# A change to a kernel

A Trainium2 kernel in Tile. Each change is traced through the code before it is run; then its result is given, and at the end why.

## The inputs

From the reference program:

~~~python
D_MODEL = 1024
BATCH = 1
SEQ = 512
DEPTH = 2
GRID_W = 64
CTX_LEN = 256
N_MIXERS = 2
N_CONV_LAYERS = (DEPTH + 1) // 2
N_ATTN_LAYERS = DEPTH // 2
CONV_WIDTH = 31
HEAD_DIM = 64
N_HEADS = D_MODEL // HEAD_DIM
N_KV_HEADS = N_HEADS // 4
GQA_GROUP = N_HEADS // N_KV_HEADS
QKV_DIM = (N_HEADS + 2 * N_KV_HEADS) * HEAD_DIM
WINDOW = 128
BLOCK = 128
ROPE_BASE = 10000.0
D_FF = 2816
FFN_CONV_WIDTH = 3
EPS = 1e-6
NEG = -1e30
DEPTH_2 = 1
MIX_WIDTH = D_MODEL
ATTN_HEADS = 6
ATTN_KV_HEADS = 2
ATTN_GROUP = ATTN_HEADS // ATTN_KV_HEADS
ATTN_WIDTH = ATTN_HEADS * HEAD_DIM
ATTN_KV_WIDTH = ATTN_KV_HEADS * HEAD_DIM
BLOCK_Q = 128
N_BUCKETS = 32
MAX_EXACT = N_BUCKETS // 2
MAX_DISTANCE = WINDOW
RWKV_HEADS = 6
RWKV_HEAD_DIM = 64
RWKV_WIDTH = RWKV_HEADS * RWKV_HEAD_DIM
D_DECAY_LORA = 32
D_AAA_LORA = 32
D_MV_LORA = 16
D_GATE_LORA = 64
RWKV_SHIFT_COLS = 3 * RWKV_WIDTH + D_DECAY_LORA + D_AAA_LORA + D_GATE_LORA
MEM_TOKENS = 256
MEM_HEADS = 4
CONV_WIDTH_2 = 3
def setup_inputs(seed=0):
    out = dict(first_inputs(seed))
    for name, value in second_inputs(seed + 1).items():
        if name != "x":
            out[name + "_2"] = value
    return out
def setup_inputs(seed=0):
    import zlib
    import numpy as np
    out = dict(_drawn_inputs(seed))
    spreads = {}
    factors = {'norm1_g': 3.09,
     'conv_b_pw1': 8.0,
     'conv_b_dw': 4.605,
     'conv_ln_g': 2.749,
     'conv_ln_b': 7.936,
     'conv_b_pw2': 4.519,
     'attn_sink': 64.0,
     'ffn_b_dw': 4.151,
     'attn_q_norm_2': 5.678,
     'attn_k_norm_2': 5.225,
     'attn_sinks_2': 41.488,
     'rwkv_w2_2': 8.394,
     'rwkv_k_k_2': 26.946,
     'rwkv_ln_b_2': 33.91,
     'mem_norm_g_2': 6.989,
     'mem_q_norm_2': 8.0,
     'mem_k_norm_2': 8.0,
     'conv_b_2': 11.91,
     'rel_bias_2': 4.381,
     'rwkv_a2_2': 3.026,
     'rwkv_k_a_2': 4.545,
     'rwkv_ln_w_2': 6.387,
     'ffn_norm_g_2': 2.743}
    for name, (base, spread) in spreads.items():
        noise = np.random.default_rng([zlib.crc32(name.encode()), seed]).standard_normal(out[name].shape)
        drawn = base * np.exp(spread * noise) if base else spread * noise
        out[name] = jnp.asarray(drawn.astype(out[name].dtype))
    for name, factor in factors.items():
        out[name] = (out[name] * factor).astype(out[name].dtype)
    return out
~~~

## The kernel

This version passes the check below. Parts that the changes do not touch are left out, as marked.

~~~python
import math
from contextlib import ExitStack, contextmanager
import numpy as np
import concourse.bass as bass
import concourse.tile as tile
from concourse import mybir
F32 = mybir.dt.float32
F32R = mybir.dt.float32r
AF = mybir.ActivationFunctionType
ALU = mybir.AluOpType
AX = mybir.AxisListType
PSUM = bass.MemoryType.PSUM
D = 1024
KT = D // 128
SEQ = 512
# ... lines 16 to 40 left out
def build(tc, ins, out, stop=None, dbg=None):
# ... lines 42 to 44 left out
def _build(ctx, tc, ins, out, stop, dbg):
    nc = tc.nc
    pe, act, dve, pool, sp = nc.tensor, nc.scalar, nc.vector, nc.gpsimd, nc.sync
# ... lines 48 to 72 left out
    def ps(cols=512, tag="mm", parts=128):
        n = cur.turn.get(tag, 0)
        cur.turn[tag] = n + 1
        p, bufs = cur.tags[tag][n % len(cur.tags[tag])]
        return p.tile([parts, cols], F32, tag=tag, bufs=bufs, name=tag)
    def wk(cols, tag, bufs=1, dt=F32, parts=128, first=False):
        p, bufs = cur.sm, cur.bufs.get(tag, bufs)
        if cur.st and tag in ("cv", "u"):
            n = cur.turn.get(tag, 0)
            cur.turn[tag] = n + 1
            p, bufs = (cur.st, 2) if first or n % bufs < 2 else (p, bufs - 2)
        return p.tile([parts, cols], dt, tag=tag, bufs=bufs, name=tag)
# ... lines 85 to 87 left out
    sp.dma_start(out=vec, in_=ins["vecs"])
    ident = cst.tile([128, 128], F32, name="ident")
    sp.dma_start(out=ident, in_=ins["ident"])
# ... lines 91 to 99 left out
    def load_unit(src, u, cols=2048):
        raw = cur.wp.tile([128, 2048], F32, tag="raw", bufs=cur.raw, name="raw")
        sp.dma_start(out=raw[:, :cols], in_=src[u][:, :cols])
        return raw
    def split_w(raw, h, p=None):
# ... lines 105 to 109 left out
        hi = p.tile([128, 1024], F32R, tag="wh", bufs=n, name="wh")
        lo = p.tile([128, 1024], F32R, tag="wl", bufs=n, name="wl")
# ... lines 112 to 114 left out
    def first_up(wup):
        cur.nw, cur.early_w = 0, True
        raw = cur.wa.tile([128, 1024], F32, tag="raw", bufs=1, name="raw")
        sp.dma_start(out=raw, in_=wup[0][:, 0:1024])
        return split_w(raw, 0, cur.wa)
    def mm3(pieces, w, xs, first, last, mcol):
        whi, wlo = w
        xhi, xlo = xs
        c = slice(mcol, mcol + 128)
        for p, s in pieces:
            pe.matmul(p, whi[:, c], xhi[:, s], start=first, stop=False)
        for p, s in pieces:
            pe.matmul(p, whi[:, c], xlo[:, s], start=False, stop=False)
        for p, s in pieces:
            pe.matmul(p, wlo[:, c], xhi[:, s], start=False, stop=last)
# ... lines 130 to 132 left out
    def stats_R(tiles, T, pre=None):
        nt = T // 128
        S = None
        for k, row in enumerate(tiles):
            with early(k):
# ... lines 138 to 142 left out
                if S is None:
                    S = q
                else:
                    S2 = wk(T + 6, "u", 3, first=True)
                    dve.tensor_tensor(out=S2[:, :T], in0=S[:, :T], in1=q[:, :T], op=ALU.add)
                    S = S2
        pc = ps(nt, tag="aux")
# ... lines 150 to 152 left out
    def rstd_from(pc, nt, scale=1.0 / D, eps=eps_t):
# ... lines 154 to 160 left out
            pb = ps(n * 128, tag="aux")
# ... lines 162 to 164 left out
    def rms_R(tiles, T, R=None):
        pc, nt = stats_R(tiles, T)
# ... lines 167 to 173 left out
    def ffn(first, h, X, R, wup, wdn, fw, fb, T, shifted, g2, finish=None, CH=2, hook=None):
# ... lines 175 to 222 left out
        def up(j):
            cur.early_w = j < FT - 2
            if j:
                raw = load_unit(wup, j)
                ca = conv_in(j, split_w(raw, 0))
            else:
                ca = conv_in(j, first)
                raw = cur.wp.tile([128, 2048], F32, tag="raw", bufs=cur.raw, name="raw")
# ... lines 231 to 238 left out
        def down(fs):
# ... lines 240 to 245 left out
            for m in range(KT):
# ... lines 247 to 251 left out
                for i, (p, _) in enumerate(pieces):
                    hs = h[m][i]
# ... lines 254 to 288 left out
    def new_X(T=TOK + 2):
# ... lines 290 to 295 left out
        sp.dma_start(out=t, in_=ins["ada1"][cb, kp])
        return t
    def ada_pe(u, scp):
        g, k = divmod(u, KT)
        if k == 0:
            cur.ada = ps(512, tag="aux")
# ... lines 302 to 307 left out
        row = wk(512, "arow", 1)
        act.copy(out=row, in_=p)
        pc = ps(512, tag="aux")
# ... lines 311 to 316 left out
    def ada_dve(i, units):
        for cb in range(12):
            both = cb < 4
# ... lines 320 to 331 left out
            pc = ps(8, tag="aux")
# ... lines 333 to 342 left out
    def shift_cols(X, i, chunk, n=2):
# ... lines 344 to 352 left out
    NPE = (4, 4, 4, 4, 4, 4, 4, 5)
    ORD = (8, 'x', 9, 10, 'q', 11)
    LAT, CT = slice(0, SEQ), slice(SEQ, TOK)
    cur.raw, cur.w = 3, 3
# ... lines 357 to 360 left out
    with sub("a_x", "xp"), sub("a_w", "wp"), sub("a_s", "sm"):
# ... lines 362 to 372 left out
        S = None
        for k in range(KT):
# ... lines 375 to 377 left out
            if S is None:
                S = q
            else:
                S2 = wk(AW, "accp", 2)[:, 0:TOK]
                dve.tensor_tensor(out=S2, in0=S, in1=q, op=ALU.add)
                S = S2
        pc = ps(6)
# ... lines 385 to 401 left out
        X = new_X(TOK)
# ... lines 403 to 421 left out
        shifts, parts = {}, {}
        dwt = wk(512, "dwt")
        sp.dma_start(out=dwt, in_=ins["dwt"])
# ... lines 425 to 430 left out
        def pw1(j):
# ... lines 432 to 439 left out
            else:
                pC2 = pC
                raw = load_unit(ins["pw1"], j)
# ... lines 443 to 482 left out
        def dwconv(j, dg, which=(0, 1)):
            n, S, acc = NPE[j], shifts[j], parts[j]
# ... lines 485 to 501 left out
                p = ps(a.stop - a.start, tag="aux")
# ... lines 503 to 506 left out
        def sums(j, which=(0, 1), sq=None):
# ... lines 508 to 530 left out
        def norm_stats(i):
# ... lines 532 to 536 left out
            pt = ps(64 * n)
# ... lines 538 to 566 left out
        X = new_X(TOK)
        tiles = [(ps(512), ps(256)) for _ in range(3)]
# ... lines 569 to 583 left out
        for i, s in enumerate((LAT, CT)):
            for k in range(KT):
# ... lines 586 to 588 left out
                if i == 0 or k < 4:
                    for w, t in zip(ws2, tiles):
                        mm3([(t[i], s)], w, X[k], k == 0, k == KT - 1, k * 128)
        for w, t in zip(ws2, tiles):
            for k in range(4, KT):
                mm3([(t[1], CT)], w, X[k], False, k == KT - 1, k * 128)
# ... lines 595 to 599 left out
        for m in range(3, KT):
            t = (ps(512), ps(256))
            w, = pw2_weights((m,))
            for k in range(KT):
                mm3([(t[0], LAT), (t[1], CT)], w, X[k], k == 0, k == KT - 1, k * 128)
# ... lines 605 to 609 left out
    with sub("b_x", "xp", "right"), sub("b_a", "wa", "right"), sub("b_t", "st", "right"), sub("b_s", "sm", "right"), sub("b_g", "gt"), sub("b_w", "wp"):
        X = new_X()
        with early(0):
            shift_cols(X, 0, 3)
            gp = gain("gp20", "n2g0", 0, 4)
            first = first_up(ins["up0"])
# ... lines 616 to 621 left out
        def hook(j):
            for _ in range(48 * (j + 1) // (FT - 1) - 48 * j // (FT - 1)):
                next(steps, None)
        ffn(first, h, X, R, ins["up0"], ins["dn0"], "f0_w", "f0_b", TOK, True, [mod[0][:, 40:48, q] for q in range(2)], hook=hook)
        for _ in steps:
# ... lines 627 to 634 left out
    cur.raw, cur.w, cur.early_w = 2, 2, False
# ... lines 636 to 660 left out
    sp.dma_start(out=rope, in_=ins["rope"])
    mask = wk(640 + 512, "mask")
    sp.dma_start(out=mask, in_=ins["mask1"])
# ... lines 664 to 666 left out
    def proj(w, u):
# ... lines 668 to 675 left out
        act.copy(out=s2, in_=pa[:, 0:2])
        for n, (p, _, s) in enumerate(pieces):
            o = slice(256 * n, 256 * n + 256)
            dve.tensor_tensor(out=u[:, o], in0=p[:, 2:258] if n == 0 else p, in1=R[:, o], op=ALU.mult)
        for n, s in enumerate((slice(0, 512), slice(512, 768))):
            act.activation(out=u[:, s], in_=u[:, s], func=AF.Identity, bias=s2[:, n : n + 1])
    def rotate(u, sw):
        for b in range(4):
            sp.dma_start(out=sw[32 * b : 32 * b + 32], in_=u[32 * (b ^ 1) : 32 * (b ^ 1) + 32, :512])
# ... lines 685 to 689 left out
    def key_value(m):
        if m % 2 == 0:
            cur.raw2 = load_unit(ins["qkv"], m // 2)
        u = crk(TOK + 6, "u")[:, :TOK]
        proj(split_w(cur.raw2, m % 2), u)
        if m < 10:
            rotate(u, crk(TOK + 2, "cv")[:, :512])
            for i in range(2):
                g, r, o = 2 * (m - 8) + i, slice(64 * i, 64 * i + 64), slice(64 - 64 * i, 128 - 64 * i)
                act.activation(out=kh[g][r], in_=u[r], func=AF.Copy)
                dve.tensor_tensor(out=kl[g][r], in0=u[r], in1=kh[g][r], op=ALU.subtract)
                sp.dma_start(out=kh[g][o].bitcast(F32), in_=kh[g][r].bitcast(F32))
                sp.dma_start(out=kl[g][o].bitcast(F32), in_=kl[g][r].bitcast(F32))
        else:
            g = slice(2 * (m - 10), 2 * (m - 10) + 2)
            for t0, n in ((0, 4), (4, 2)):
                pt = ps(n * 128, tag="aux")
                for t in range(n):
                    pe.transpose(pt[:, t * 128 : (t + 1) * 128], u[:, (t0 + t) * 128 : (t0 + t + 1) * 128], ident)
                act.copy(out=va[:, t0 : t0 + n, g], in_=pt.rearrange("p (t g d) -> p t g d", t=n, g=2))
    def normed():
        for k in range(KT):
# ... lines 712 to 715 left out
            dve.scalar_tensor_tensor(out=XQ[k][1], in0=t, scalar=s, in1=XQ[k][0].bitcast(F32), op0=ALU.add, op1=ALU.subtract)
# ... lines 717 to 720 left out
    SBUF, PBUF = 8, 4
# ... lines 722 to 726 left out
    def queries(g):
        raw = load_unit(ins["qkv"], g)
        for j in range(2):
            u = cq.tile([128, 512], F32, tag="qu", bufs=2, name="qu")
            p = ps(512)
            gemm_up([(p, slice(0, 512))], split_w(raw, j), XQ)
            act.mul(out=u, in_=p, mul=-0.125)
            rotate(u, cq.tile([128, 512], F32, tag="sw", bufs=1, name="sw"))
            lo = cq.tile([128, 512], F32R, tag="ql", bufs=2, name="ql")
            q = [qp[g % 2].tile([128, 512], F32R, tag="qs", bufs=4, name="qs") for i in range(2)]
            for i in range(2):
                r = slice(64 * i, 64 * i + 64)
                act.activation(out=q[i][r], in_=u[r], func=AF.Copy)
            for i in range(2):
                r = slice(64 * i, 64 * i + 64)
                dve.tensor_tensor(out=lo[r], in0=u[r], in1=q[i][r], op=ALU.subtract)
                sp.dma_start(out=q[i][64 - 64 * i : 128 - 64 * i].bitcast(F32), in_=lo[r].bitcast(F32))
# ... lines 744 to 753 left out
    with sub("c_b", "oa"), sub("c_a", "sm", "right"), banks("c_p1", mm=1), banks("c_p2", sc=2), banks("c_p0", po=1), banks("c_p3", aux=2):
        qp[1] = cur.sm
        def attend(g, b):
# ... lines 757 to 763 left out
            for i in range(4):
# ... lines 765 to 772 left out
                P.append(s)
# ... lines 774 to 778 left out
            for i in range(4):
                pool.tensor_tensor(out=P[i][:, :W], in0=P[i][:, :W], in1=l4[:, i : i + 1].to_broadcast([128, W]), op=ALU.mult)
            po = ps(256, tag="po")
            keys = blocks + [4, 5]
            for n, t in enumerate(keys):
                pt = ps(512, tag="aux")
                for i in range(4):
                    pe.transpose(pt[:, i * 128 : (i + 1) * 128], P[i // 2 + i % 2 * 2][:, n * 128 : (n + 1) * 128], ident)
                p = wk(512, "p", 3)
                act.copy(out=p, in_=pt)
# ... lines 789 to 794 left out
            act.activation(out=oh, in_=o, func=AF.Copy)
            dve.tensor_tensor(out=ol, in0=o, in1=oh, op=ALU.subtract)
        def wo(g, cols=512, tags=("mm",)):
            raw = load_unit(ins["wo"], g)
            ws = [split_w(raw, 0), split_w(raw, 1)]
            for c0 in range(0, 512, cols):
                for m in range(KT):
                    t = tags[m % len(tags)]
                    p = (ps(512) if t == "mm" else ps(1024, tag="sc"))[:, 0:cols]
                    for i in range(2):
                        mm3([(p, slice(c0, c0 + cols))], ws[i], [x[:, i] for x in ob[g]], i == 0, i == 1, m * 128)
                    dve.scalar_tensor_tensor(out=hl[m][:, c0 : c0 + cols], in0=p, scalar=mod[1][:, 16 + m, 0:1], in1=hl[m][:, c0 : c0 + cols], op0=ALU.mult, op1=ALU.add)
                    cur.done[m] = tc.cur_priority
        for g in range(4):
            for b in range(4):
# ... lines 810 to 812 left out
                if (g, b) in WOP:
                    with tc.issue_after(cur.mark.ins) if WOI else ExitStack():
# ... lines 815 to 824 left out
    sp.dma_start(out=blk2, in_=ins["blk2"])
    def head_sums(pc, tiles, T):
        nt = T // 128
        for i, t in enumerate(tiles):
            q = wk(T + 2, "cv", 3)
            act.activation(out=q[:, :T], in_=t, func=AF.Square)
            for b in range(nt):
                c = (i * nt + b) * 2
                pe.matmul(pc[:, c : c + 2], q[:, b * 128 : (b + 1) * 128], blk2, start=True, stop=True)
    def head_bcast(r, i, T):
        nt = T // 128
        x = wk(T + 6, "u", 3)
        dve.tensor_copy(out=x[:, :T].rearrange("p (c d) -> p c d", d=64), in_=r[:, 2 * nt * i : 2 * nt * (i + 1)].unsqueeze(2).to_broadcast([128, 2 * nt, 64]))
        pb = ps(T, tag="aux")
        for b in range(nt):
            pe.transpose(pb[:, b * 128 : (b + 1) * 128], x[:, b * 128 : (b + 1) * 128], ident)
        return pb
    def head_norm(tiles, T, gains):
        n = 2 * len(tiles) * (T // 128)
        pc = ps(n, tag="aux")
        head_sums(pc, tiles, T)
        r = wk(48, "hr", 2)
        act.activation(out=r[:, :n], in_=pc, func=AF.Sqrt, scale=1.0 / 64, bias=eps_t)
        dve.reciprocal(out=r[:, :n], in_=r[:, :n])
        for i, t in enumerate(tiles):
            pb = head_bcast(r, i, T)
            dve.scalar_tensor_tensor(out=t, in0=pb, scalar=gains[i], in1=t, op0=ALU.mult, op1=ALU.mult)
    def stack_q(src, e, dst):
        r, o = slice(64 * e, 64 * e + 64), slice(64 - 64 * e, 128 - 64 * e)
        act.activation(out=dst[r], in_=src[r], func=AF.Copy)
        dve.tensor_tensor(out=dst[o], in0=src[r], in1=dst[r], op=ALU.subtract)
    def double_k(src, e, hi, lo):
        r = slice(64 * e, 64 * e + 64)
        for o in (slice(0, 64), slice(64, 128)):
            act.activation(out=hi[o], in_=src[r], func=AF.Copy)
        for o in (slice(0, 64), slice(64, 128)):
            dve.tensor_tensor(out=lo[o], in0=src[r], in1=hi[r], op=ALU.subtract)
    def token_v(src, nt, dst):
        pt = ps(nt * 128, tag="aux")
        for t in range(nt):
            pe.transpose(pt[:, t * 128 : (t + 1) * 128], src[:, t * 128 : (t + 1) * 128], ident)
        act.copy(out=dst, in_=pt.rearrange("p (t g d) -> p t g d", t=nt, g=2))
    hl1 = [[t] for t in hl]
    mkp = ctx.enter_context(ExitStack())
    mkv = mkp.enter_context(tc.tile_pool(name="mkv", bufs=1, side="right", reuse_waits="tile"))
# ... lines 870 to 873 left out
    cur.raw, cur.w = 3, 4
    with (sub("d_a", "wa"), sub("d_x", "xp"), sub("d_s", "sm"), sub("d_m", "mem"), sub("d_g", "gt"), sub("d_w", "wp"),
          banks("d_p2", aux=2), banks("d_p1", mm=3), banks("d_p0", mm=3)):
        X = new_X(SEQ + 2)
        with early(0):
            shift_cols(X, 1, 3, 1)
            gp = gain("gp21", "n2g1", 1, 4, 1)
            first = first_up(ins["up1"])
# ... lines 882 to 885 left out
        def memory():
            old, cur.sm = cur.sm, cur.mem
            mt = [wk(256, f"mt{k}") for k in range(KT)]
            for k in range(KT):
                sp.dma_start(out=mt[k], in_=ins["memT"][k])
# ... lines 891 to 893 left out
            pc, nt = stats_R([[t] for t in mt], 256)
            r = rstd_from(pc, nt)
            RM = wk(256, "RM")
            bcast_tokens(r, nt, RM)
            for m in range(4):
                if m % 2 == 0:
                    raw = load_unit(ins["mkv"], m // 2)
                p = ps(256)
                gemm_up([(p, slice(0, 256))], split_w(raw, m % 2), XM)
# ... lines 903 to 911 left out
        ffn(first, hl1, X, R, ins["up1"], ins["dn1"], "f1_w", "f1_b", SEQ, True, [mod[1][:, 40:48, 0]], hook=lambda j: memory() if j == MEMJ else None)
# ... lines 913 to 925 left out
    att.enter_context(banks("e_p2", aux=2))
    att.enter_context(banks("e_p1", sc=2, po=1, tr=1))
    cur.raw, cur.w, cur.early_w = 2, 2, False
    def tm(cols, tag, bufs, dt=F32):
        return mixp.tile([128, cols], dt, tag=tag, bufs=bufs, name=tag)
    def wa(cols, tag, bufs=1, dt=F32, parts=128):
        return cur.am.tile([parts, cols], dt, tag=tag, bufs=bufs, name=tag)
# ... lines 933 to 938 left out
    for i, n in enumerate(("qn", "mqn")):
# ... lines 940 to 942 left out
    sp.dma_start(out=oneh, in_=ins["onehot"])
    rb = wa(6, "rb", parts=33)
    dve.memset(rb[32:33], -1e30)
    sp.dma_start(out=rb[0:32], in_=ins["rel_bias"])
    scr = ctx.enter_context(tc.tile_pool(name="scr", bufs=1, space=bass.MemoryType.DRAM)).tile([128, 6 * 384], F32, name="scr")
    def relative_bias():
        for hh in range(6):
            pb = ps(384, tag=("po", "tr")[hh % 2])
            pe.matmul(pb, rb[:, hh : hh + 1].to_broadcast([33, 128]), oneh, start=True, stop=True)
            wide = tm(512, ("bt", "kt")[hh % 2], 1)[:, 0:384]
            act.copy(out=wide, in_=pb)
            sp.dma_start(out=scr[:, hh * 384 : (hh + 1) * 384], in_=wide)
        skew = bass.AP(tensor=scr.tensor, offset=scr.offset + 127, ap=[[6 * 384 - 1, 128], [384, 6], [1, 256]])
        sp.dma_start(out=bias, in_=skew)
    def soft_tail(P, l4, W):
        dve.reciprocal(out=l4[:, : len(P)], in_=l4[:, : len(P)])
        for i, s in enumerate(P):
            pool.tensor_tensor(out=s, in0=s, in1=l4[:, i : i + 1].to_broadcast([128, W]), op=ALU.mult)
        return P
    def soft_sink(qts, kt, masks, sinks, sink4, W):
# ... lines 963 to 965 left out
        for i in range(n):
# ... lines 967 to 973 left out
            P.append(s)
        dve.tensor_tensor(out=e4[:, :n], in0=sink4, in1=m4[:, :n], op=ALU.subtract)
# ... lines 976 to 978 left out
    def soft_plain(q, hi, lo):
        m4, n4, l4 = wa(4, "m4", 3), wa(4, "n4", 3), wa(4, "l4", 3)
        P = []
        for b0 in (0, 2):
            sc = ps(512, tag="sc")
            for b in range(2):
                qb, o = q[:, (b0 + b) * 128 : (b0 + b + 1) * 128], sc[:, b * 256 : (b + 1) * 256]
                pe.matmul(o, qb, hi, start=True, stop=False)
                pe.matmul(o, qb, lo, start=False, stop=True)
            dve.tensor_reduce(out=m4[:, b0 : b0 + 2], in_=sc.rearrange("p (b j) -> p b j", b=2), axis=AX.X, op=ALU.max)
            dve.tensor_scalar(out=n4[:, b0 : b0 + 2], in0=m4[:, b0 : b0 + 2], scalar1=-1.0, scalar2=None, op0=ALU.mult)
            for b in range(2):
                s = wa(256, "s", SBUF)
                act.activation(out=s, in_=sc[:, b * 256 : (b + 1) * 256], func=AF.Exp, bias=n4[:, b0 + b : b0 + b + 1], accum_out=l4[:, b0 + b : b0 + b + 1])
                P.append(s)
        return soft_tail(P, l4, 256)
    def transposed(P, j):
        n = 128 * len(P)
        pt = ps(n, tag="tr")
        for i, x in enumerate(P):
            pe.transpose(pt[:, i * 128 : (i + 1) * 128], x[:, j * 128 : (j + 1) * 128], ident)
        t = wa(512, "p", PBUF)[:, :n]
        act.copy(out=t, in_=pt)
        return t
    def memory_attention(i):
# ... lines 1004 to 1009 left out
        act.copy(out=oa[3 + i], in_=po)
    def sliding_attention(b):
# ... lines 1012 to 1015 left out
        for g in range(2):
            hs = [3 * g + i for i in range(3)]
            P += soft_sink([qa[x][:, c] for x in hs], (kah[g][:, k0 : k0 + W], kal[g][:, k0 : k0 + W]), [bias[:, x, 256 - W :] for x in hs], [V("sink2", x) for x in hs], V("sink2", 3 * g, 3), W)
# ... lines 1019 to 1021 left out
        for g, parts in ((0, ((0, slice(0, 256)), (1, slice(0, 128)))), (1, ((1, slice(128, 384)), (0, slice(256, 384))))):
            for j in range(nt):
                for e, s in parts:
                    pe.matmul(po[64 * e : 64 * e + 64, s], vaa[:, k0 // 128 + j, g], p[j][e][:, s], start=j == 0, stop=j == nt - 1)
        for i in range(3):
            act.copy(out=oa[i][:, c], in_=po[:, i * 128 : (i + 1) * 128])
    E05 = float(np.exp(np.float32(-0.5)))
# ... lines 1029 to 1032 left out
    def v4(x):
        return x.rearrange("p (t c) -> p t c", t=4)
    def prep(i):
        o = B()
        mm = "mm" if i else "aux"
# ... lines 1038 to 1053 left out
        pool.tensor_tensor(out=sw, in0=L, in1=sw, op=ALU.subtract)
# ... lines 1055 to 1057 left out
        act.copy(out=o.lend, in_=lam[:, 63:512:64])
# ... lines 1059 to 1062 left out
        pc = ps(8, tag="aux")
        for b in range(4):
            pe.matmul(pc[:, 2 * b : 2 * b + 2], q[:, b * 128 : (b + 1) * 128], blk2, start=True, stop=True)
        rn = tm(8, "rn", 2)
        act.activation(out=rn, in_=pc, func=AF.Sqrt)
# ... lines 1068 to 1070 left out
        dve.tensor_copy(out=x.rearrange("p (c d) -> p c d", d=64), in_=rn.unsqueeze(2).to_broadcast([128, 8, 64]))
        pb = ps(512, tag="aux")
        for b in range(4):
            pe.transpose(pb[:, b * 128 : (b + 1) * 128], x[:, b * 128 : (b + 1) * 128], ident)
        kkn = q
        dve.scalar_tensor_tensor(out=kkn, in0=pb, scalar=V("k_k", i), in1=k, op0=ALU.mult, op1=ALU.mult)
        o.AR = AR = tp(1024, "AR").rearrange("p (t s c) -> p t s c", t=4, s=2)
        dve.tensor_tensor(out=AR[:, :, 0], in0=v4(kkn), in1=v4(sw), op=ALU.mult)
        pool.tensor_tensor(out=AR[:, :, 1], in0=v4(r), in1=v4(lam), op=ALU.mult)
# ... lines 1080 to 1091 left out
        o.RH = RH = tp(1024, "RH").rearrange("p (t e c) -> p t e c", t=4, e=2)
        o.BT, o.KT, o.VT = [tp(512, n, "q") for n in ("BT", "KT", "VT")]
        for n, (src, dst) in enumerate(((AR, None), (bt, o.BT), (kt, o.KT), (v, o.VT))):
            pt = ps(512, tag="aux")
            for b in range(4):
                pe.transpose(pt[:, b * 128 : (b + 1) * 128], src[:, b, 0] if dst is None else src[:, b * 128 : (b + 1) * 128], ident)
            if dst is None:
                act.copy(out=RH[:, :, :, 0:64], in_=pt.rearrange("p (t e c) -> p t e c", t=4, e=2))
            else:
                act.copy(out=dst, in_=pt)
        return o
    cur.bufs = {"u": 4, "cv": 4}
    with sub("e_x", "xp"), sub("e_w", "wp"), sub("e_t", "sm"):
        X = new_X(SEQ)
# ... lines 1106 to 1108 left out
        pc, _ = stats_R(hl1, SEQ)
        r1 = rstd_from(pc, 4)
        pc, _ = stats_R(hl1, SEQ, V("fg", 0, 8))
        t = wk(4, "t4", 2)
        dve.tensor_tensor(out=t, in0=pc, in1=r1[:, :4], op=ALU.mult)
# ... lines 1114 to 1120 left out
        def shifted(u, m, dst):
            d = wk(514, "cv", 3)
            pool.tensor_tensor(out=d[:, :512], in0=u[:, 0:512], in1=u[:, 1:513], op=ALU.subtract)
# ... lines 1124 to 1126 left out
        def product(n):
            raw = cur.wp.tile([128, 1024], F32, tag="raw", bufs=cur.raw, name="raw")
            sp.dma_start(out=raw, in_=ins["w_in"][n])
            products[n] = ps(512, tag=ETAG[n] if n < len(ETAG) else "mm")
            gemm_up([(products[n], slice(0, 512))], split_w(raw, 0), X)
        for n in range(len(ETAG)):
            product(n)
        for n, (name, i) in enumerate(order):
# ... lines 1135 to 1140 left out
            if name in ("l", "r", "k", "v"):
                pool.memset(u[:, 0:1], 0.0)
                dve.tensor_tensor(out=u[:, 1:513], in0=p, in1=R, op=ALU.mult)
            else:
                u = u[:, 0:512]
                dve.tensor_tensor(out=u, in0=p, in1=R, op=ALU.mult)
            if name in ("l", "r", "k", "v"):
                shifted(u, {"r": 0, "k": 3, "v": 6, "l": 9}[name] + i, lora if name == "l" else rkv[name][i])
                if n == PREPN:
                    sp.dma_start(out=rc1, in_=ins["rwc"][:, 0:640])
                    lw = tm(384, "lw", 1)
# ... lines 1152 to 1162 stand in the diff
                continue
            if name == "va":
                token_v(u, 4, vaa)
            else:
                head_norm([u], 512, [V("kn") if name == "ka" else gq[:, 0:1] if name == "qa" else gq[:, 1:2]])
                for e in range(2):
                    if name == "ka":
                        double_k(u, e, kah[e], kal[e])
                    else:
                        stack_q(u, e, (qa if name == "qa" else qm)[2 * i + e])
# ... lines 1173 to 1189 left out
    mix.enter_context(sub("f_p", "sm"))
    prp = cur.sm
    st = [first_prep, None, None]
    att.close()
    mix.enter_context(sub("e_r", "sm"))
    mix.enter_context(banks("r_p0", mm=2, aux=2))
    mix.enter_context(banks("r_p1", rw=RW, **({"wo": 1} if RW == 3 else {})))
    obh, obl = [[mixp.tile([128, 512], F32R, tag=f"{n}{i}", name=f"ob{n}{i}") for i in range(3)] for n in "rk"]
    def ftmp():
        return wk(512, "f", 4)
# ... lines 1200 to 1275 stand in the diff
                cr, b = hs[n % 2], n // 2
                pz, px = pzx[n % 2][hr, b * 64 : b * 64 + 64], pzx[n % 2][hr, 256 + b * 64 : 320 + b * 64]
                vc = slice(b * 128 + 64 * e, b * 128 + 64 * e + 64)
                pe.matmul(pz, G[e][cr, b, 0:64], o.BT[cr, vc], start=True, stop=True)
                pe.matmul(px, o.BT[cr, vc], G[e][cr, b, 64:128], start=True, stop=False)
                pe.matmul(px, o.KT[cr, vc], o.VT[cr, vc], start=False, stop=True)
        QT = ftmp()
        dve.tensor_tensor(out=v4(QT), in0=v4(pq), in1=o.AR[:, :, 1], op=ALU.add)
        AT = ftmp()
        half = lambda x, q: x.rearrange("p (b q c) -> p b q c", b=4, q=2)[:, :, q]
        for q in range(2):
            dve.tensor_tensor(out=half(AT, q), in0=pzx[q][:, 0:256].rearrange("p (b c) -> p b c", b=4), in1=eye64.unsqueeze(1).to_broadcast([128, 4, 64]), op=ALU.add)
        lend = o.lend
        S = ftmp()
        XS = ftmp()
        for q in range(2):
            dve.tensor_tensor(out=half(XS, q), in0=pzx[q][:, 256:512].rearrange("p (b c) -> p b c", b=4), in1=lend[:, q::2].unsqueeze(2).to_broadcast([128, 4, 64]), op=ALU.mult)
        act.copy(out=S[:, 64:128], in_=XS[:, 0:64])
        for n in range(1, 7):
            p = ps(64, tag="aux")
            for e in range(2):
# ... lines 1297 to 1313 stand in the diff
        pe.matmul(pm, blk1, y, start=True, stop=True)
        dve.scalar_tensor_tensor(out=y, in0=pm, scalar=-1.0 / 64, in1=y, op0=ALU.mult, op1=ALU.add)
        q = ftmp()
        act.activation(out=q, in_=y, func=AF.Square)
        pc = ps(8, tag="aux")
        for b in range(4):
            pe.matmul(pc[:, 2 * b : 2 * b + 2], q[:, b * 128 : (b + 1) * 128], blk2, start=True, stop=True)
        rn = wk(8, "rn", 2)
        act.activation(out=rn, in_=pc, func=AF.Sqrt, scale=1.0 / 64, bias=gn_t)
        dve.reciprocal(out=rn, in_=rn)
        x = ftmp()
        dve.tensor_copy(out=x.rearrange("p (c d) -> p c d", d=64), in_=rn.unsqueeze(2).to_broadcast([128, 8, 64]))
        pb = ps(512, tag="aux")
        for b in range(4):
            pe.transpose(pb[:, b * 128 : (b + 1) * 128], x[:, b * 128 : (b + 1) * 128], ident)
# ... lines 1329 to 1333 left out
        act.activation(out=obh[i], in_=y, func=AF.Copy)
        dve.tensor_tensor(out=obl[i], in0=y, in1=obh[i], op=ALU.subtract)
        if stop == "f":
            dump(f"ob{i}", y)
    def w_out_attention():
        xs = []
        for k in range(5):
            xs.append((wk(512, "oh", 5, F32R), tm(512, "of", 5, F32R) if k else wk(512, "ol", 1, F32R)))
            act.activation(out=xs[k][0], in_=oa[k], func=AF.Copy)
            dve.tensor_tensor(out=xs[k][1], in0=oa[k], in1=xs[k][0], op=ALU.subtract)
        for m in range(KT):
            raw, hi, lo = wk(640, "wr"), wk(640, "wh", dt=F32R), wk(640, "wl", dt=F32R)
            sp.dma_start(out=raw, in_=ins["w_oa"][m])
            act.activation(out=hi, in_=raw, func=AF.Copy)
            dve.tensor_tensor(out=lo, in0=raw, in1=hi, op=ALU.subtract)
            p = ps(512, tag="wo")
            for k in range(5):
# ... lines 1351 to 1370 stand in the diff
        w_out_attention()
    grams(0, st[0])
    for l in range(5):
        level(st[0], l)
    st[1] = prep(1)
    grams(1, st[1])
    finish(0, st[0])
    st[2] = prep(2)
    for l in range(5):
        level(st[1], l)
# ... lines 1381 to 1393 left out
    cur.raw, cur.w = 3, 4
    with (sub("g_a", "wa"), sub("g_x", "xp"), sub("g_t", "st"), sub("g_s", "sm"), sub("g_g", "gt"), sub("g_w", "wp"),
          banks("g_p2", aux=2), banks("g_p1", mm=2), banks("g_p0", mm=4)):
        X = new_X(SEQ)
        with early(0):
            first = first_up(ins["up2"])
# ... lines 1400 to 1403 left out
        ffn(first, hl1, X, R, ins["up2"], ins["dn2"], "f2_w", "f2_b", SEQ, False, None, finish=lambda m: sp.dma_start(out=out[m], in_=hl[m]))
def _cols(v):
    return np.asarray(v).reshape(-1, 128).T
# ... lines 1407 to 1411 left out
def _rope():
    t = np.arange(SEQ)
    inv = np.float32(10000.0) ** (-np.arange(16, dtype=np.float32) / np.float32(16))
    ang = np.concatenate([(t // 64).astype(np.float32)[:, None] * inv, (t % 64).astype(np.float32)[:, None] * inv], axis=1).T
    c, s = np.cos(ang), np.sin(ang)
    return np.concatenate([np.concatenate([c] * 4), np.concatenate([-s, s] * 2)], axis=1).astype(np.float32)
def _mask1():
    q, k = np.arange(128)[:, None], np.arange(128)[None, :]
    prev = np.where(q - (k - 128) <= 128, 0.0, 1e30)
    nxt = np.where(k + 128 - q <= 128, 0.0, 1e30)
    z = np.zeros((128, 128))
    return np.concatenate([prev, z, nxt, z, z, prev, z, z, z], axis=1).astype(np.float32)
def _onehot():
    d = 255 - np.arange(384)
    f = np.maximum(d, 1).astype(np.float32)
    large = 16 + (np.log(f / np.float32(16)) / np.float32(math.log(8.0)) * np.float32(16)).astype(np.int32)
    bucket = np.where(d < 16, d, np.minimum(large, 31))
    valid = (d >= 0) & (d < 128)
# ... lines 1430 to 1441 stand in the diff
    two = lambda v: np.concatenate([v, v]).reshape(128, 1)
    rep = lambda v: np.broadcast_to(v.reshape(1, -1), (128, v.size))
    f3 = lambda w: np.concatenate([_cols(w[t]) for t in range(3)], axis=1)
    vec = {
        "c": np.concatenate([_cols(a["c"][0]), _cols(a["c_ctx"])], axis=1), "ada_b0": _cols(a["ada_b"][0]), "ada_b1": _cols(a["ada_b"][1]),
        "n1g0": _cols(a["norm1_g"][0]), "n1g1": _cols(a["norm1_g"][1]), "n2g0": _cols(a["norm2_g"][0]), "n2g1": _cols(a["norm2_g"][1]),
        "fg": _cols(a["final_g"]), "b_pw1": _cols(a["conv_b_pw1"][0]),
        "b_dw": _cols(a["conv_b_dw"][0]), "ln_g": _cols(a["conv_ln_g"][0]), "ln_b": _cols(a["conv_ln_b"][0]), "b_pw2": _cols(a["conv_b_pw2"][0]),
        "f0_w": f3(a["ffn_w_dw"][0]), "f0_b": _cols(a["ffn_b_dw"][0]), "f1_w": f3(a["ffn_w_dw"][1]), "f1_b": _cols(a["ffn_b_dw"][1]),
        "mix_g": _cols(a["mix_norm_g_2"][0]), "mem_g": _cols(a["mem_norm_g_2"][0]), "ffn_g": _cols(a["ffn_norm_g_2"][0]),
# ... lines 1452 to 1458 left out
    p = {"vecs": np.concatenate([vec[n].reshape(128, -1) for n, _ in _VECS], axis=1)}
    t = np.pad(a["conv_w_dw"][0], ((0, 1), (0, 0)))
    p["dwt"] = np.concatenate([t.reshape(8, 4, 8, 4, 32).transpose(4, 1, 2, 3, 0).reshape(128, 256), t.reshape(32, 8, 128).transpose(2, 1, 0).reshape(128, 256)], axis=1)
    p["ident"] = np.eye(128, dtype=np.float32)
    p["xT"] = np.concatenate([a["x"][0], a["ctx"][0]], axis=0).T.reshape(KT, 128, TOK)
    p["rwc"] = _rwkv_consts()
    p["lora2"] = np.concatenate([a["rwkv_w2_2"][0], a["rwkv_a2_2"][0], a["rwkv_g2_2"][0]], axis=0)
    t = a["w_out_2"][0].reshape(KT, 128, 1024)
    p["w_ob"] = t[3:6]
    p["w_oa"] = t[[0, 1, 2, 6, 7]].reshape(5, 128, KT, 128).transpose(2, 1, 0, 3).reshape(KT, 128, 640)
    p["blk2"] = np.repeat(np.eye(2, dtype=np.float32), 64, axis=0)
# ... lines 1470 to 1482 left out
    p["pw1"] = np.concatenate([t[:8], t[8:]], axis=2)
    p["pw2"] = _pairs(_mtiles(a["conv_w_pw2"][0]))
    for n, w in (("up0", a["ffn_w_up"][0]), ("up1", a["ffn_w_up"][1]), ("up2", a["w_up_2"][0])):
        t = _mtiles(w)
        p[n] = np.concatenate([t[:FT], t[FT:]], axis=2)
    for n, w in (("dn0", a["ffn_w_down"][0]), ("dn1", a["ffn_w_down"][1]), ("dn2", a["w_down_2"][0])):
        p[n] = _pairs(w.reshape(FT, 128, 1024))
    return {k: np.ascontiguousarray(v) for k, v in p.items()}
def kernel(**inputs):
# ... lines 1492 to 1495 left out
    ins = {k: nc.dram_tensor(f"in_{k}", v.shape, mybir.dt.from_np(v.dtype), kind="ExternalInput").ap() for k, v in arrays.items()}
    out = nc.dram_tensor("out", (KT, 128, SEQ), F32, kind="ExternalOutput").ap()
    with tile.TileContext(nc, schedule_with_timeline_sim=True) as tc:
        build(tc, ins, out)
    r = run_bass_kernel_spmd(nc, [{f"in_{k}": v for k, v in arrays.items()}], core_ids=[0])
    got = r.results[0]["out"]
    return np.ascontiguousarray(got.reshape(D, SEQ).T)[None]
~~~

## The check

Each version is built for the chip and then run in the instruction-level simulator with its race detector on. The run must end, and the outputs must be finite and agree with the reference within bounds. A version can fail by a data race, a semaphore race, a deadlock, NaN or inf, wrong values, a read of memory that it has not written, or a refusal by the build. The simulator fills memory that was never written with NaN and refuses most reads of bytes that still belong to an earlier tile. Tile gives a tile its slot at its first write; tiles of one tag take their slots in the order in which the code first writes them, while other ready work may be reordered; a deadlock over slots is found when the kernel is built.

## Change 1, to the kernel above

~~~diff
--- before.py
+++ after.py
@@ -1152,11 +1152,11 @@
                     sp.dma_start(out=lw, in_=ins["lora2"])
                     first_prep = prep(0)
                     rc = []
-                    for c, w in ((640, 512), (1152, 448), (1600, 384)):
+                    for c, w in ((640, 512), (1152, 192)):
                         rc.append(tmp()[:, :w])
                         sp.dma_start(out=rc[-1], in_=ins["rwc"][:, c : c + w])
-                    m4k, eye64, pair = rc[0], rc[1][:, 0:64], rc[1][:, 64:192]
-                    lev = [rc[1][:, 192 + 128 * i : 320 + 128 * i] for i in range(2)] + [rc[2][:, 128 * i : 128 * i + 128] for i in range(3)]
+                    m4k, eye64, pair = rc[0][:, 0:256], rc[0][:, 256:320], rc[0][:, 320:384]
+                    lev = [rc[0][:, 384 + 64 * i : 448 + 64 * i] for i in range(2)] + [rc[1][:, 64 * i : 64 * i + 64] for i in range(3)]
                 if name == "l":
                     act.activation(out=lora[0:32], in_=lora[0:32], func=AF.Tanh)
                     act.activation(out=lora[64:128], in_=lora[64:128], func=AF.Sigmoid)
@@ -1200,76 +1200,75 @@
     def rw():
         return ps(512, tag="rw")
     def nmt(dt=F32):
-        return wk(512, "NM", 18, dt=dt)
+        return wk(1024, "NM", 9, dt=dt)
+    hs = [slice(0, 64), slice(64, 128)]
+    bq = [(b, hs[q], slice(b * 64, b * 64 + 64)) for b in range(4) for q in range(2)]
+    def c4(x):
+        return x.rearrange("p (b c) -> p b c", c=64)
     def grams(i, o):
         o.NM, o.X, o.XT = [], [], []
         for e in range(2):
-            hr = slice(64 * e, 64 * e + 64)
-            NM = []
-            XT = wk(512, f"XT{e}", 3)
-            pk = ps(256, tag="aux")
+            hr = hs[e]
+            nm = nmt()
+            NM = nm.rearrange("p (b m c) -> p b m c", b=4, m=4)
             for b in range(4):
-                c = slice(b * 128, (b + 1) * 128)
                 if b % 2 == 0:
                     p2 = ps(512)
                 p = p2[:, b % 2 * 256 : b % 2 * 256 + 256]
                 for x, s in ((o.kt, 0), (o.bt, 128)):
                     for q in range(2):
                         ch = slice(b * 128 + 64 * q, b * 128 + 64 * q + 64)
-                        pe.matmul(p[64 * q : 64 * q + 64, s : s + 128], x[hr, ch], o.AR[hr, b, :, 64 * q : 64 * q + 64], start=True, stop=True)
-                nm = nmt()
-                both = p.rearrange("p (m c) -> p m c", c=64).unsqueeze(2).to_broadcast([128, 4, 2, 64])
-                dve.tensor_tensor(out=nm.rearrange("p (m q c) -> p m q c", m=4, q=2), in0=both, in1=m4k.rearrange("p (m q c) -> p m q c", m=4, q=2), op=ALU.mult)
-                pool.tensor_tensor(out=nm[:, 256:384], in0=nm[:, 256:384], in1=ident, op=ALU.add)
-                pool.tensor_tensor(out=XT[:, c], in0=nm[:, 256:384], in1=pair, op=ALU.mult)
-                pe.matmul(pk[:, b * 64 : (b + 1) * 64], nm[:, 0:128], o.VT[:, b * 128 + 64 * e : b * 128 + 64 * e + 64], start=True, stop=True)
-                NM.append(nm)
-            X = wk(512, f"X{e}", 2)
-            pt = rw()
-            for b in range(4):
-                pe.transpose(pt[:, b * 128 : (b + 1) * 128], XT[:, b * 128 : (b + 1) * 128], ident)
+                        pe.matmul(p[hs[q], s : s + 128], x[hr, ch], o.AR[hr, b, :, 64 * q : 64 * q + 64], start=True, stop=True)
+                if b % 2:
+                    dve.tensor_tensor(out=nm[:, b * 256 - 256 : b * 256 + 256].rearrange("p (b x) -> p b x", b=2), in0=p2.rearrange("p (b x) -> p b x", b=2),
+                                      in1=m4k.unsqueeze(1).to_broadcast([128, 2, 256]), op=ALU.mult)
+            pool.tensor_tensor(out=NM[:, :, 2], in0=NM[:, :, 2], in1=eye64.unsqueeze(1).to_broadcast([128, 4, 64]), op=ALU.add)
+            XT = wk(256, f"XT{e}", 3)
+            pool.tensor_tensor(out=c4(XT), in0=NM[:, :, 2], in1=pair.unsqueeze(1).to_broadcast([128, 4, 64]), op=ALU.mult)
+            pk = ps(256, tag="aux")
+            for b, r, c in bq:
+                pe.matmul(pk[r, c], NM[r, b, 0], o.VT[r, b * 128 + 64 * e : b * 128 + 64 * e + 64], start=True, stop=True)
+            X = wk(256, f"X{e}", 2)
+            pt = rw()[:, 0:256]
+            for b, r, c in bq:
+                pe.matmul(pt[r, c], XT[r, c], ident[r, r], start=True, stop=True)
             act.copy(out=X, in_=pt)
-            act.copy(out=o.RH[:, :, e, 64:128], in_=pk.rearrange("p (t c) -> p t c", t=4))
+            act.copy(out=o.RH[:, :, e, 64:128], in_=c4(pk))
             o.NM.append(NM)
             o.X.append(X)
             o.XT.append(XT)
     def level(o, l):
         for e in range(2):
             X, XT, NM = o.X[e], o.XT[e], o.NM[e]
-            T = wk(512, f"T{e}", 2)
-            p = rw()
-            for b in range(4):
-                c = slice(b * 128, (b + 1) * 128)
-                pe.matmul(p[:, c], NM[b][:, 256:384], X[:, c], start=True, stop=True)
-            dve.tensor_tensor(out=v4(T), in0=v4(p), in1=lev[l].unsqueeze(1).to_broadcast([128, 4, 128]), op=ALU.mult)
+            T = wk(256, f"T{e}", 2)
+            p = rw()[:, 0:256]
+            for b, r, c in bq:
+                pe.matmul(p[r, c], NM[r, b, 2], X[r, c], start=True, stop=True)
+            dve.tensor_tensor(out=c4(T), in0=c4(p), in1=lev[l].unsqueeze(1).to_broadcast([128, 4, 64]), op=ALU.mult)
             if l < 4:
-                p = rw()
-                for b in range(4):
-                    c = slice(b * 128, (b + 1) * 128)
-                    pe.matmul(p[:, c], XT[:, c], T[:, c], start=True, stop=True)
-                o.X[e] = wk(512, f"X{e}", 2)
+                p = rw()[:, 0:256]
+                for b, r, c in bq:
+                    pe.matmul(p[r, c], XT[r, c], T[r, c], start=True, stop=True)
+                o.X[e] = wk(256, f"X{e}", 2)
                 act.copy(out=o.X[e], in_=p)
-            p = rw()
-            for b in range(4):
-                c = slice(b * 128, (b + 1) * 128)
-                pe.matmul(p[:, c], T[:, c], XT[:, c], start=True, stop=True)
-            o.XT[e] = wk(512, f"XT{e}", 3)
+            p = rw()[:, 0:256]
+            for b, r, c in bq:
+                pe.matmul(p[r, c], T[r, c], XT[r, c], start=True, stop=True)
+            o.XT[e] = wk(256, f"XT{e}", 3)
             dve.tensor_copy(out=o.XT[e], in_=p)
     def finish(i, o):
         G = []
         for e in range(2):
             p = rw()
-            for b in range(4):
-                pe.matmul(p[:, b * 128 : (b + 1) * 128], o.XT[e][:, b * 128 : (b + 1) * 128], o.RH[:, b, e], start=True, stop=True)
-            g = wk(512, f"T{e}", 2)
+            for b, r, c in bq:
+                pe.matmul(p[r, b * 128 : (b + 1) * 128], o.XT[e][r, c], o.RH[r, b, e], start=True, stop=True)
+            g = wk(512, f"G{e}", 1)
             act.mul(out=g, in_=p, mul=-1.0)
             G.append(v4(g))
-        hs = [slice(0, 64), slice(64, 128)]
         pq, pzx = ps(512), [ps(512), ps(512)]
-        for b in range(4):
-            c = slice(b * 128, (b + 1) * 128)
+        for b, r, _ in bq:
             for e in range(2):
-                pe.matmul(pq[hs[e], c], G[e][:, b, 0:64], o.NM[e][b][:, 384:512], start=True, stop=True)
+                pe.matmul(pq[hs[e], b * 128 + r.start : b * 128 + r.stop], G[e][r, b, 0:64], o.NM[e][r, b, 3], start=True, stop=True)
         for e in range(2):
             hr = hs[e]
             for n in range(8):
@@ -1297,17 +1296,15 @@
                 pe.matmul(p[hs[e]], AT[hs[e], n * 64 : n * 64 + 64], S[hs[e], n * 64 : n * 64 + 64], start=True, stop=True)
             dve.scalar_tensor_tensor(out=S[:, n * 64 + 64 : n * 64 + 128], in0=p, scalar=lend[:, n : n + 1], in1=XS[:, n * 64 : n * 64 + 64], op0=ALU.mult, op1=ALU.add)
         py = ps(512)
-        for b in range(4):
-            c = slice(b * 128, (b + 1) * 128)
+        for n, (b, r, _) in enumerate(bq):
+            nn = slice(n * 64, n * 64 + 64)
             for e in range(2):
-                pe.matmul(py[hs[e], c], G[e][:, b, 64:128], o.NM[e][b][:, 384:512], start=True, stop=False)
+                pe.matmul(py[hs[e], nn], G[e][r, b, 64:128], o.NM[e][r, b, 3], start=True, stop=False)
             for e in range(2):
-                pe.matmul(py[hs[e], c], o.VT[:, b * 128 + 64 * e : b * 128 + 64 * e + 64], o.NM[e][b][:, 128:256], start=False, stop=False)
-            for n in (2 * b, 2 * b + 1):
-                nn = slice(n * 64, n * 64 + 64)
-                for e in range(2):
-                    if n > 0:
-                        pe.matmul(py[hs[e], nn], S[hs[e], nn], QT[hs[e], nn], start=False, stop=n % 2 == 1)
+                pe.matmul(py[hs[e], nn], o.VT[r, b * 128 + 64 * e : b * 128 + 64 * e + 64], o.NM[e][r, b, 1], start=False, stop=n == 0)
+            for e in range(2):
+                if n > 0:
+                    pe.matmul(py[hs[e], nn], S[hs[e], nn], QT[hs[e], nn], start=False, stop=True)
         y = ftmp()
         act.copy(out=y, in_=py)
         pm = ps(512)
@@ -1351,20 +1348,16 @@
                 mm3([(p, slice(0, 512))], (hi, lo), xs[k], k == 0, k == 4, k * 128)
             dve.tensor_tensor(out=hl[m], in0=p, in1=hl[m], op=ALU.add)
     def w_out(n, x):
-        hi, lo = [], []
-        for c in range(2):
-            raw = nmt()
-            sp.dma_start(out=raw, in_=ins["w_ob"][n][:, c * 512 : (c + 1) * 512])
-            hi.append(nmt(F32R))
-            lo.append(nmt(F32R))
-            act.activation(out=hi[c], in_=raw, func=AF.Copy)
-            dve.tensor_tensor(out=lo[c], in0=raw, in1=hi[c], op=ALU.subtract)
+        raw, hi, lo = nmt(), nmt(F32R), nmt(F32R)
+        sp.dma_start(out=raw, in_=ins["w_ob"][n])
+        act.activation(out=hi, in_=raw, func=AF.Copy)
+        dve.tensor_tensor(out=lo, in0=raw, in1=hi, op=ALU.subtract)
         return hi, lo, x
     def w_out_add(parts):
         for m in range(KT):
             p = ps(512)
             for i, (hi, lo, x) in enumerate(parts):
-                mm3([(p, slice(0, 512))], (hi[m // 4], lo[m // 4]), x, i == 0, i == len(parts) - 1, m % 4 * 128)
+                mm3([(p, slice(0, 512))], (hi, lo), x, i == 0, i == len(parts) - 1, m * 128)
             dve.tensor_tensor(out=hl[m], in0=p, in1=hl[m], op=ALU.add)
             cur.done[m] = tc.cur_priority
     with tc.high_priority(offset=WPRI):
@@ -1430,12 +1423,11 @@
     return np.concatenate([(bucket[None] == np.arange(32)[:, None]) & valid[None], ~valid[None]]).astype(np.float32)
 def _rwkv_consts():
     i, j = np.arange(128)[:, None], np.arange(128)[None, :]
-    same = i // 64 == j // 64
-    su, iu = same & (i < j), same & (i <= j)
-    parts = [np.broadcast_to(np.arange(512)[None] % 64 != 0, (128, 512)), same, su, iu, su, iu, np.concatenate([np.eye(64)] * 2)]
-    parts.append(np.eye(128) - ((i // 2 == j // 2) & (i < j)))
+    parts = [np.broadcast_to(np.arange(512)[None] % 64 != 0, (128, 512)), i // 64 == j // 64]
+    i, j = np.arange(128)[:, None] % 64, np.arange(64)[None, :]
+    parts += [i < j, i <= j, i < j, i <= j, i == j, (i == j) * 1 - ((i // 2 == j // 2) & (i < j))]
     for s in (2, 4, 8, 16, 32):
-        parts.append(np.eye(128) - ((i // (2 * s) == j // (2 * s)) & (i % (2 * s) >= s) & (j % (2 * s) < s)))
+        parts.append((i == j) * 1 - ((i // (2 * s) == j // (2 * s)) & (i % (2 * s) >= s) & (j % (2 * s) < s)))
     return np.concatenate([np.asarray(p, np.float32) for p in parts], axis=1)
 def _pack(i):
     a = {k: np.asarray(v) for k, v in i.items()}
~~~

### Trace

1. Hunks, in order.
- Constant loads: two loads (640..1152, 1152..1344) instead of three; `m4k` 256 wide, `eye64`, `pair` and `lev` 64 wide.
- `nmt`, `hs`, `bq`, `c4`: tag NM becomes 9 × 1024 columns; `bq` lists (b, partition half q, columns b*64..b*64+64).
- `grams`: one `nm` per e; `pk` (aux) and `pt` (rw) are written by 64-row matmuls on halves `r`; X and XT are 256 wide.
- `level`: the same 64-row matmuls into `rw()[:, 0:256]`.
- `finish`: new tag G{e}; `pq` is written by matmuls with inputs on partitions `r` and outputs on `hs[e]`.
- `py` loop: per chunk n, with inputs on `r` or `hs[e]` and outputs on `hs[e]`.
- `w_out`, `w_out_add`: 1024-wide weights, column `m * 128`.
- `_rwkv_consts`: 64-column masks over `i % 64`.

2. Do the constant slices match the table? Widths: 512 + 128 = 640 for `rc1`; then four masks of 64 (640..896), eye (896..960), pair (960..1024), five levels (1024..1344). In `rc[0]` (base 640): `m4k` 0:256, `eye64` 256:320, `pair` 320:384, `lev[0..1]` 384:512. `rc[1]` (base 1152, width 192) holds `lev[2..4]` and ends at 1344, the table width. Every slice lands on its own part.

3. Space and slots. NM: 9 × 4096 = 36864 bytes, equal to 18 × 2048. Per e, XT/X/T fall from 7 × 2048 = 14336 to 7 × 1024 = 7168, and G adds 2048, a net drop. `grams` takes 2 NM tiles per call, 6 in all; each `w_out` takes 3. Before, the counts were 8 and 6 of 18, so the proportions are not worse. G{e} has one slot, and its last readers are the `py` matmuls of the same `finish`. The calls to `w_out` are in left-out lines.

4. Is `nm` written before it is read? b=1 writes columns 0:512 from `p2` (b=0 and b=1), and b=3 writes 512:1024. Each 256-wide `p` is filled by s=0 and s=128 on both halves q. The pool add on `NM[:, :, 2]` and the `XT` product follow and touch SBUF only. The two consecutive pool instructions use the same partitions per core. The layout m=0..3 (kt·A, kt·R, bt·A, bt·R) matches su, iu, su, iu.

5. Row tiles in `grams` and `level`. For `pk`, `pt` and `p`: entry (b=0, q=0) reads partitions 0:64 and writes `[0:64, 0:64]`; (0, 1) reads 64:128 and writes `[64:128, 0:64]`; the last, (3, 1), writes `[64:128, 192:256]`. Row tiles alternate within one bank, but the output partitions follow the input partitions, so quadrants 0-1 always belong to row tile 0 and quadrants 2-3 to row tile 64. The Trainium skill, "PSUM — Partial Sum Buffer", gives the measured collision per bank × quadrant. These writes never share a quadrant across row tiles. Each is `start=True, stop=True`, so clearing bits harms no open group. `ident[r, r]` is a 64×64 identity on the same partitions as `XT[r, c]`, giving a legal fp32 transpose. The first matmul loop of `finish` has the same form, `p[r, ...]`.

6. Row tiles in `pq`. The line is `pe.matmul(pq[hs[e], b * 128 + r.start : b * 128 + r.stop], G[e][r, b, 0:64], o.NM[e][r, b, 3], ...)`. By hand:
- b=0, r=0:64, e=0: row tile 0, output partitions 0:64, columns 0:64.
- same, e=1: row tile 0, partitions 64:128, columns 0:64.
- b=0, r=64:128, e=0: row tile 64, partitions 0:64, columns 64:128.
- same, e=1: row tile 64, partitions 64:128, columns 64:128.
- last: b=3, r=64:128, columns 448:512.

`pq` is one `ps(512)` tile, one bank. The first and third matmuls are different row tiles writing quadrants 0-1 of that bank, 64 fp32 columns each. Does anything separate them? Their columns are disjoint and both carry `start=True, stop=True`; no data dependency joins them. Their inputs `G[0]`, `G[1]` and `NM` are complete beforehand, so no wait falls between. Tile gives two TensorE instructions queue order only, which does not cover row tiles that write one bank × quadrant; here each row tile needs its own PSUM tile, or a wait or an explicit drain between them. The same PSUM page states that different row tiles may not access one bank at the same time, that software must synchronise them, and that such writes into one bank × quadrant raise the collision error at 4 or more columns. The old loop contracted over all 128 partitions (`G[e][:, b, 0:64]`), a single row tile. This conflict is new.

7. The unchanged neighbour confirms the rule the kernel kept. `pzx = [ps(512), ps(512)]` is indexed by `n % 2`, with `cr = hs[n % 2]`: one PSUM tile per row tile, with output on `hr`. `pq` now has the same input and output structure and a single tile.

8. Row tiles in `py`. n=1 has r=64:128. The G and VT matmuls are row tile 64 into `py[hs[0], 64:128]`; the S matmul for e=0 is row tile 0 into the same elements. These accumulate on the same bytes, and the old code mixed a 128-row matmul with 64-row ones there. From n=0 (row tile 0, columns 0:64) to n=1 (row tile 64, columns 64:128), quadrants 0-1 are again shared across row tiles with no wait. This is a second instance, met after `pq`.

9. Accumulation bits in `py`. Per n, `start=True` for e=0 clears quadrants 0-1 and for e=1 quadrants 2-3; group n closes before n+1 starts. n=0 stops at the VT matmul and never reads `S[:, 0:64]`, which is unwritten. n=7 reads `S[:, 448:512]`, written by loop trip n=6. Chunk n = 2b+q matches `nn`. Bits and values hold.

10. `w_out`: `ins["w_ob"][n]` is [128, 1024], matching `raw`; `mm3` slices `m * 128` up to 1024. `hi` is written by ACT and `lo` by DVE before `mm3` reads them.

11. Weighing. Constants, shapes, slots, written bytes and accumulation flags close (steps 2-4, 9, 10). The diagonal-tile matmuls of step 5 stay in separate quadrants; they would matter only under a per-bank rule, and would then be the same fault class, met earlier in `grams(0)`. The fault found is the unsynchronised pair of row tiles writing one bank × quadrant in `pq` in `finish(0, st[0])`, repeated in `py`. It is present in the instruction stream on every schedule, since nothing orders those matmuls beyond the queue. The forecast is a PSUM bank conflict reported as a race; a refusal at build time or an unnoticed pass are the lesser alternatives.

Verdict before the run: it fails with a data race (chance of passing: 22 in 100).

### Result

The version failed with a data race.

~~~text
PsumBankConflict: PSUM bank conflict (core 0): PE WRITE(mm_17179) and the earlier PE WRITE(mm_17179) both use PSUM bank 1, partitions 0-31, and nothing orders them: the earlier instruction is PE instruction #10143 and engine PE is only synchronized with PE instructions through #10140. PSUM collision: two Tensor Engine matmuls from different row tiles (stationary operands at SBUF partitions 0 and 64, tiling mode 64x64) write the same PSUM bank quadrant (partitions 0-63 and 0-63) without ordering. The PE array runs different row tiles of one tiling mode concurrently; on trn2 this is NRT error 1004 (PSUM_COLLISION) at 4 or more fp32 columns per matmul and silently wrong sums at 1-2 columns.
Prior Instruction I-17182 :  PE Matmult wait:S[Activation_49]>=1238 out=[dt.float32@mm_17179_set:[[512, 64], [1, 64]]] in=[dt.float32@NM_16591_set+192:[[1024, 64], [1, 64]], dt.float32@G0_17166_set:[[512, 64], [1, 64]]] start_tensor_calc=True stop_tensor_calc=True tile_size=(64, 64) tile_position=(0, 0) 
Current Instruction I-17184 :  PE Matmult out=[dt.float32@mm_17179_set+64:[[512, 64], [1, 64]]] in=[dt.float32@NM_16591_set+65728:[[1024, 64], [1, 64]], dt.float32@G0_17166_set+32768:[[512, 64], [1, 64]]] start_tensor_calc=True stop_tensor_calc=True tile_size=(64, 64) tile_position=(64, 0) 
~~~

## Trying a fix

Step 6 found this: I-17182 and I-17184 are its first and third `pq` matmuls, row tiles 0 and 64, in bank 1; PE is synchronized only through #10140, short of #10143. Step 8's `py` needs the same cure: one PSUM tile per row tile, summed after evacuation.

~~~diff
--- before.py
+++ after.py
@@ -1266,8 +1266,11 @@
             act.mul(out=g, in_=p, mul=-1.0)
             G.append(v4(g))
-        pq, pzx = ps(512), [ps(512), ps(512)]
-        for b, r, _ in bq:
+        pq, pzx = [ps(512)[:, 0:256] for _ in range(2)], [ps(512), ps(512)]
+        for b, r, c in bq:
             for e in range(2):
-                pe.matmul(pq[hs[e], b * 128 + r.start : b * 128 + r.stop], G[e][r, b, 0:64], o.NM[e][r, b, 3], start=True, stop=True)
+                pe.matmul(pq[r.start // 64][hs[e], c], G[e][r, b, 0:64], o.NM[e][r, b, 3], start=True, stop=True)
+        QT = ftmp()
+        for q in range(2):
+            dve.tensor_tensor(out=v4(QT)[:, :, 64 * q : 64 * q + 64], in0=c4(pq[q]), in1=o.AR[:, :, 1, 64 * q : 64 * q + 64], op=ALU.add)
         for e in range(2):
             hr = hs[e]
@@ -1279,6 +1282,4 @@
                 pe.matmul(px, o.BT[cr, vc], G[e][cr, b, 64:128], start=True, stop=False)
                 pe.matmul(px, o.KT[cr, vc], o.VT[cr, vc], start=False, stop=True)
-        QT = ftmp()
-        dve.tensor_tensor(out=v4(QT), in0=v4(pq), in1=o.AR[:, :, 1], op=ALU.add)
         AT = ftmp()
         half = lambda x, q: x.rearrange("p (b q c) -> p b q c", b=4, q=2)[:, :, q]
@@ -1296,16 +1297,20 @@
                 pe.matmul(p[hs[e]], AT[hs[e], n * 64 : n * 64 + 64], S[hs[e], n * 64 : n * 64 + 64], start=True, stop=True)
             dve.scalar_tensor_tensor(out=S[:, n * 64 + 64 : n * 64 + 128], in0=p, scalar=lend[:, n : n + 1], in1=XS[:, n * 64 : n * 64 + 64], op0=ALU.mult, op1=ALU.add)
-        py = ps(512)
+        py = [ps(512), ps(512)]
         for n, (b, r, _) in enumerate(bq):
             nn = slice(n * 64, n * 64 + 64)
             for e in range(2):
-                pe.matmul(py[hs[e], nn], G[e][r, b, 64:128], o.NM[e][r, b, 3], start=True, stop=False)
+                pe.matmul(py[n % 2][hs[e], nn], G[e][r, b, 64:128], o.NM[e][r, b, 3], start=True, stop=False)
             for e in range(2):
-                pe.matmul(py[hs[e], nn], o.VT[r, b * 128 + 64 * e : b * 128 + 64 * e + 64], o.NM[e][r, b, 1], start=False, stop=n == 0)
+                pe.matmul(py[n % 2][hs[e], nn], o.VT[r, b * 128 + 64 * e : b * 128 + 64 * e + 64], o.NM[e][r, b, 1], start=False, stop=n == 0 or e != n % 2)
             for e in range(2):
                 if n > 0:
-                    pe.matmul(py[hs[e], nn], S[hs[e], nn], QT[hs[e], nn], start=False, stop=True)
+                    pe.matmul(py[e][hs[e], nn], S[hs[e], nn], QT[hs[e], nn], start=e != n % 2, stop=True)
         y = ftmp()
-        act.copy(out=y, in_=py)
+        for q in range(2):
+            act.copy(out=half(y, q), in_=half(py[q], q))
+        for e in range(2):
+            a = half(y, 1 - e)[hs[e], e:]
+            dve.tensor_tensor(out=a, in0=half(py[e], 1 - e)[hs[e], e:], in1=a, op=ALU.add)
         pm = ps(512)
         pe.matmul(pm, blk1, y, start=True, stop=True)
~~~

Each `pq` and `py` tile now receives one row tile only. `QT` is formed before `pzx` is written, so two `mm` slots suffice. The copies read only chunks that G and VT wrote; the adds read only S-only groups, skipping the unwritten chunk 0 of `py[1]`. Accumulation groups in one quadrant stay sequential. New risks are slot pressure on `mm`, now one tile more in each phase, and a later fault in `w_out` that this one hid. Neither looks strong, so passing is likely. Chance of passing: 82 in 100.

The patched version passed the check.

The patch cures the fault: `pq` and `py` get one bank per row tile, with no wait added to quiet the check. The run confirms the two splits together, neither alone; the patched version was not run on a chip. With the printed `mm=2`, `pzx` can no longer be written while both `pq` tiles await `QT`, so that overlap is given up. Under the rule per bank × quadrant, the code printed shows no further place to mend.

## Why change 1 failed

The rule that decides the case stands in the Trainium skill, "PSUM — Partial Sum Buffer": two TensorE writes from different row tiles of one tiling mode into one bank × quadrant collide, even on disjoint columns. Tile adds only queue order between them. At 64 fp32 columns a chip would raise error 1004. Before the change, `G[e][:, b, 0:64]` spanned 128 partitions and so was one row tile.

The trace in hindsight. Step 6 decided it, and step 8 named the second place. One clause of step 6, "complete beforehand, so no wait falls between", was a guess: the first matmul of the pair itself waits on Activation, and the e=1 matmul between the two may wait for `G[1]`; such a wait would not order the pair. Step 3 rested on left-out lines for the `w_out` calls. The runs settle for the checker the doubt that step 11 raised about the matmuls of step 5: it judges per bank × quadrant, for the patched version keeps them as they were and passes. Step 8's `py` conflict never showed in a run of its own; the patched version removes it.

To carry over. When a change cuts 128-row matmuls into 64-row ones, list the input start partition and the output partitions of every matmul into each PSUM tile. Two input starts of one tiling mode writing the same output quadrant of one bank need separate PSUM tiles, or a wait that covers the earlier write or an explicit drain between them, even on disjoint columns.
